# Transformer layer with gated linear attention, convolution branch and gated feed-forward

A Trainium2 kernel in Tile, and a series of changes to it. Each change is traced through the code, then its result is given.

The kernel holds features on partitions and tokens along the free dimension, and splits weights and activations into F32R parts `hi` and `lo`, so that `mm3` builds each product from three matmuls, or from two where `wlo` is None. Python generators for the convolution, the attention head and the layer norm are stepped from `tick` between matmul blocks, which interleaves VectorE and ScalarE work with TensorE work. The feed-forward part keeps 28 operand slots and runs 22 units with a seven-product block scheme, then stores `act_d` to DRAM and reloads it for the down projection in two token halves. Wide tiles share one tag of 35 slots, weights pass through three-deep buffers, and small tiles live in the pool `sm`. Tile derives the semaphores from the accesses, and `pin` additionally holds chosen instructions in program order.

## The inputs

The reference program's inputs, by name, type and shape:

~~~text
x: float32 [1, 1024, 1024]
meta_tokens: float32 [16, 1024]
norm_mix_g: float32 [1, 1024]
w_in: float32 [1, 1024, 7184]
w_alpha_up: float32 [1, 16, 512]
b_alpha: float32 [1, 512]
gla_norm_g: float32 [1, 1024]
w_gla_o: float32 [1, 1024, 1024]
conf_dw_w: float32 [1, 31, 1024]
conf_dw_b: float32 [1, 1024]
conf_ln_g: float32 [1, 1024]
conf_ln_b: float32 [1, 1024]
w_conf_o: float32 [1, 1024, 1024]
w_out: float32 [1, 1024, 1024]
norm_ffn_g: float32 [1, 1024]
w_up: float32 [1, 1024, 5632]
ffn_dw_w: float32 [1, 3, 2816]
ffn_dw_b: float32 [1, 2816]
w_down: float32 [1, 2816, 1024]
final_norm_g: float32 [1024]
~~~

## The kernel

This version passes the check below.

~~~python
from collections import deque
from contextlib import ExitStack
import numpy as np
import concourse.bass as bass
import concourse.tile as tile
from concourse import mybir
from concourse.masks import make_identity
F32 = mybir.dt.float32
F32R = mybir.dt.float32r
U8 = mybir.dt.uint8
AF = mybir.ActivationFunctionType
ALU = mybir.AluOpType
P = 128
D = 1024
KT = D // P
SEQ = 1024
META = 16
L = SEQ + META
T0 = META - 2
LQ = L - T0
HEADS = 4
DVH = 256
CH = 128
NCH = SEQ // CH
TAU = 16.0
CONV_K = 31
DFF = 2816
FT = DFF // P
G = 2
RMS_EPS = 1e-6
LN_EPS = 1e-5
SLOT = 1056
CHUNKS_S = [(0, 256), (256, 392), (648, 392)]
CHUNKS_L = [(0, 348), (348, 346), (694, 346)]
HT = 516
QT = HT // 2
HEADS_UP = 4
CHUNKS_H = [(0, QT), (QT, QT), (HT, QT), (HT + QT, LQ - HT - QT)]
CHUNKS_Q = [(0, 342), (342, 342), (684, 342)]
BANDS = [64, 32, 16]
FINE = [8, 4, 2, 1]
PV = {}
_o = 0
for _n, _w in [("mix_g", KT), ("b_alpha", HEADS), ("gla_g", KT), ("dw_w", KT * CONV_K), ("dw_b", KT),
               ("ln_g", KT), ("ln_b", KT), ("ffn_g", KT), ("fdw_w", FT * 3), ("fdw_b", FT), ("fin_g", KT)]:
    PV[_n] = _o
    _o += _w
NPV = _o
def level_masks():
    m = np.zeros((P, len(FINE), CH), np.float32)
    j, i = np.arange(P)[:, None], np.arange(P)[None, :]
    for n, s in enumerate(FINE):
        m[:, n] = (j // (2 * s) == i // (2 * s)) & (j % (2 * s) < s) & (i % (2 * s) >= s)
    return m.reshape(P, -1)
def build(ctx, tc, xT, w_mix, w_o3, w_up, w_dn, w_au, pvec, masks, outT):
    nc = tc.nc
    V, S, PO, PE = nc.vector, nc.scalar, nc.gpsimd, nc.tensor
    cst = ctx.enter_context(tc.tile_pool(name="cst", bufs=1))
    slots = ctx.enter_context(tc.tile_pool(name="slots", bufs=35))
    wraw = ctx.enter_context(tc.tile_pool(name="wraw", bufs=3))
    wspl = ctx.enter_context(tc.tile_pool(name="wspl", bufs=3))
    sm = ctx.enter_context(tc.tile_pool(name="sm", bufs=2))
    uid = [0]
    banks = {}
    def open_banks(**pools):
        if "stack" in banks:
            banks["stack"].close()
            banks.clear()
        banks["stack"] = ExitStack()
        for name, (bufs, width) in pools.items():
            uid[0] += 1
            pool = tc.tile_pool(name=f"{name}_{uid[0]}", bufs=bufs, space=bass.MemoryType.PSUM)
            banks[name] = (banks["stack"].enter_context(pool), width)
    dr = ctx.enter_context(tc.tile_pool(name="dr", bufs=1, space=bass.MemoryType.DRAM))
    def slot(dt=F32, nm="s"):
        uid[0] += 1
        return slots.tile([P, SLOT], dt, tag="slot", name=f"{nm}_{uid[0]}")
    def bank(name):
        uid[0] += 1
        pool, width = banks[name]
        return pool.tile([P, width], F32, tag=name, name=f"{name}_{uid[0]}")
    def psum():
        return bank("prod")[:, :512] if "prod" in banks else bank("mm")
    def psumg():
        return bank("prod")[:, :512] if "prod" in banks else bank("g")
    open_banks(mm=(4, 512), g=(4, 512))
    def small(shape, tag, dt=F32, bufs=None):
        uid[0] += 1
        return sm.tile(shape, dt, tag=tag, name=f"{tag}_{uid[0]}", bufs=bufs)
    def tmp512():
        return small([P, 516], "t512", bufs=6)
    pv = cst.tile([P, NPV], F32, name="pv")
    ones = cst.tile([P, P], F32, name="ones")
    V.memset(ones, 1.0 / D)
    ident = cst.tile([P, P], F32, name="ident")
    make_identity(nc, ident)
    msk = cst.tile([P, len(FINE) * CH], U8, name="msk")
    Pt = cst.tile([P, SEQ], F32, name="Pt")
    PO.memset(Pt, 0.0)
    wau = cst.tile([P, 512], F32R, name="wau")
    nhalf = cst.tile([P, NCH + 1], F32, name="nhalf")
    V.memset(nhalf, -0.5)
    nba = cst.tile([P, HEADS], F32, name="nba")
    def pcol(name, i):
        return pv[:, PV[name] + i : PV[name] + i + 1]
    epsr = cst.tile([P, 1], F32, name="epsr")
    V.memset(epsr, RMS_EPS)
    epsl = cst.tile([P, 1], F32, name="epsl")
    V.memset(epsl, LN_EPS)
    def exp_ln_tables():
        tc.keep_in_program_order(S.preload_act_table_set("natural_log_exp_and_others"))
    def load_alpha(src):
        with tc.high_priority(offset=10000):
            raw = wraw.tile([P, 1024], F32, tag="raw", name="wr_a")
            hl = wspl.tile([P, 1024], F32R, tag="hi", name="wh_a")
            nc.sync.dma_start(raw, src)
            S.activation(hl, raw, AF.Copy)
            lo, full = (t.rearrange("p (k n) -> p k n", n=P)[:, :, 96:112] for t in (hl, raw))
            V.tensor_tensor(lo, full, lo.bitcast(F32), op=ALU.subtract)
        return hl, None
    def pin(ins):
        if rate["pinned"]:
            tc.keep_in_program_order(ins)
    def load_raw(src):
        uid[0] += 1
        raw = wraw.tile([P, 1024], F32, tag="raw", name=f"wr_{uid[0]}")[:, : src.shape[-1]]
        nc.sync.dma_start(raw, src)
        return raw
    def split_w(raw, eng=None):
        uid[0] += 1
        n = raw.shape[-1]
        hi = wspl.tile([P, 1024], F32R, tag="hi", name=f"wh_{uid[0]}")[:, :n]
        lo = wspl.tile([P, 1024], F32R, tag="lo", name=f"wl_{uid[0]}")[:, :n]
        pin(S.activation(hi, raw, AF.Copy))
        (eng or V).tensor_tensor(lo, raw, hi.bitcast(F32), op=ALU.subtract)
        return hi, lo
    def load_w(src, eng=None, ahead=4000):
        with tc.high_priority(offset=ahead):
            raw = load_raw(src)
            if eng is not PO:
                return split_w(raw, eng)
            uid[0] += 1
            hi = wspl.tile([P, 1024], F32R, tag="hi", name=f"wh_{uid[0]}")
            lo = wspl.tile([P, 1024], F32R, tag="lo", name=f"wl_{uid[0]}")
            pin(S.activation(lo, raw, AF.Copy, scale=-1.0))
            pin(S.activation(hi, raw, AF.Copy))
            nc.gpsimd.dma_start(lo, src, accum_op=ALU.add)
            return hi, lo
    def mm3(out, whi, wlo, pairs, cols, first=True, last=True):
        n = len(pairs)
        c0, c1 = cols
        if wlo is None:
            for k, (wk, (hi, lo)) in enumerate(pairs):
                PE.matmul(out, whi[:, wk], hi[:, c0:c1], start=k == 0, stop=False)
                PE.matmul(out, whi[:, wk], lo[:, c0:c1], start=False, stop=k == n - 1)
            return
        for k, (wk, (hi, lo)) in enumerate(pairs):
            PE.matmul(out, whi[:, wk], hi[:, c0:c1], start=first and k == 0, stop=False)
            PE.matmul(out, whi[:, wk], lo[:, c0:c1], start=False, stop=False)
            PE.matmul(out, wlo[:, wk], hi[:, c0:c1], start=False, stop=last and k == n - 1)
    def operand(t, n=2 * HT, eng=None):
        hi, lo = slot(F32R, "oph"), slot(F32R, "opl")
        split(t[:, :n], hi[:, :n], lo[:, :n], eng)
        return hi, lo
    def block(w, act, chunks, off, evac, mid=None):
        whi, wlo = w
        if mid:
            pts = [psum()[:, :n] for _, n in chunks]
            for k in range(KT):
                for (c0, n), pt in zip(chunks, pts):
                    mm3(pt, whi, wlo, [(slice(k * P, (k + 1) * P), act[k])], (off + c0, off + c0 + n), k == 0, k == KT - 1)
            rate["pinned"] = True
            mid()
            for (c0, n), pt in zip(chunks, pts):
                pin(evac(pt, c0, n))
            rate["pinned"] = False
            return
        pairs = [(slice(k * P, (k + 1) * P), act[k]) for k in range(KT)]
        for c0, n in chunks:
            pt = psum()
            mm3(pt[:, :n], whi, wlo, pairs, (off + c0, off + c0 + n))
            evac(pt[:, :n], c0, n)
            tick()
    def blocks_by_chunk(items, act):
        ws = [next_w() for _ in items]
        for c in range(len(items[0][0])):
            for (whi, wlo), (chunks, off, evac) in zip(ws, items):
                c0, n = chunks[c]
                pairs = [(slice(k * P, (k + 1) * P), act[k]) for k in range(KT)]
                pt = psum()
                mm3(pt[:, :n], whi, wlo, pairs, (off + c0, off + c0 + n))
                evac(pt[:, :n], c0, n)
    def split(src, hi, lo, eng=None):
        pin(S.activation(hi, src, AF.Copy))
        (eng or V).tensor_tensor(lo, src, hi.bitcast(F32), op=ALU.subtract)
    def rsqrt_from(pt, out, n, eps, tmp):
        ms, a, _ = tmp
        V.tensor_scalar(ms, pt, eps, None, op0=ALU.add)
        S.activation(a, ms, AF.Ln)
        S.activation(a, a, AF.Exp, scale=-0.5)
        V.tensor_tensor(out, a, a, op=ALU.mult)
        V.scalar_tensor_tensor(out, out, -0.5, ms, op0=ALU.mult, op1=ALU.mult)
        V.scalar_tensor_tensor(out, out, 1.5, a, op0=ALU.add, op1=ALU.mult)
    def chunk_tmps(n):
        return [tmp512()[:, :n] for i in range(2)] + [None]
    conv_q, gla_q, ln_q = deque(), deque(), deque()
    rate = {"conv": 0.0, "gla": 0.0, "ln": 0.0, "conv_due": 0.0, "gla_due": 0.0, "ln_due": 0.0, "ahead": 10000, "pinned": False}
    def step(q):
        while q:
            if next(q[0], None) is not None:
                return
            q.popleft()
    def tick():
        for name, q in (("gla", gla_q), ("conv", conv_q), ("ln", ln_q)):
            rate[name + "_due"] = min(rate[name + "_due"] + rate[name], 64.0) if q else 0.0
            while rate[name + "_due"] >= 1.0 and q:
                step(q)
                rate[name + "_due"] -= 1.0
    def drain(q):
        while q:
            step(q)
    exp_ln_tables()
    xs = [slot(nm="x") for _ in range(KT)]
    u = [(slot(F32R, "uh"), slot(F32R, "ul")) for _ in range(KT)]
    for ci, (c0, n) in enumerate(CHUNKS_S):
        with tc.high_priority(offset=(20000, 9500, 9000)[ci]):
            for k in range(KT):
                nc.sync.dma_start(xs[k][:, c0 : c0 + n], xT[k, :, c0 : c0 + n])
        if ci == 0:
            nc.scalar.dma_start(pv, pvec)
    for c0, n in CHUNKS_S:
        pt = psumg()
        for k in range(0, KT, 2):
            xa, xb = (xs[k + e][:, c0 : c0 + n] for e in range(2))
            sa, sb = tmp512(), tmp512()
            S.activation(sa[:, :n], xa, AF.Square)
            if c0:
                S.activation(sb[:, :n], xb, AF.Square)
            else:
                V.tensor_tensor(sb[:, :n], xb, xb, op=ALU.mult)
            V.tensor_tensor(sa[:, :n], sa[:, :n], sb[:, :n], op=ALU.add)
            PE.matmul(pt[:, :n], ones, sa[:, :n], start=(k == 0), stop=(k == KT - 2))
        rs = tmp512()
        rsqrt_from(pt[:, :n], rs[:, :n], n, RMS_EPS, chunk_tmps(n))
        for k in range(KT):
            xc = xs[k][:, c0 : c0 + n]
            V.scalar_tensor_tensor(xc, xc, pcol("mix_g", k), rs[:, :n], op0=ALU.mult, op1=ALU.mult)
            split(xc, u[k][0][:, c0 : c0 + n], u[k][1][:, c0 : c0 + n], PO if k % 2 else V)
    NB_A, NB_Q, NB_K, NB_V, NB_R, NB_C1, NB_C2, NB_G, NB_H = 0, 1, 5, 9, 17, 25, 33, 41, 49
    order = [NB_A]
    for h in range(HEADS):
        order += [NB_Q + h, NB_K + h, NB_V + 2 * h, NB_V + 2 * h + 1]
        for i in (2 * h, 2 * h + 1):
            order += [NB_C2 + i, NB_C1 + i]
        if h:
            order += [NB_R + 2 * h - 2, NB_R + 2 * h - 1]
    order += [NB_G + i for i in range(8)] + [NB_R + 6, NB_R + 7] + [NB_H + i for i in range(8)]
    seq = [w_mix[i] for i in order]
    w_alpha = seq[0]
    seq += [w_o3[i] for i in range(16)]
    seq += [w_o3[16 + i] for _ in range(2) for i in range(8)]
    wq = deque()
    wpos = [0]
    def prefetch(n):
        while wpos[0] < len(seq) and len(wq) < n:
            src = seq[wpos[0]]
            wq.append(load_alpha(src) if src is w_alpha else load_w(src, PO if wpos[0] < 51 else V, rate["ahead"]))
            wpos[0] += 1
    def next_w(ahead=1):
        prefetch(ahead + 1)
        return wq.popleft()
    y_d = [dr.tile([P, LQ], F32, name=f"y_d{i}") for i in range(KT)]
    og_d = [dr.tile([P, LQ], F32, name=f"og_d{i}") for i in range(KT)]
    gg_d = [dr.tile([P, LQ], F32, name=f"gg_d{i}") for i in range(KT)]
    gc_d = [dr.tile([P, LQ], F32, name=f"gc_d{i}") for i in range(KT)]
    a_sb = slot(F32R, "a")
    def ev_a(pt, c0, n):
        sl = slice(c0, c0 + n)
        S.activation(a_sb[:, sl], pt, AF.Copy)
        V.tensor_tensor(a_sb[32:48, sl], pt[32:48], a_sb[32:48, sl].bitcast(F32), op=ALU.subtract)
    def copy_ev(dst, scale=1.0):
        return lambda pt, c0, n: S.activation(dst[:, c0 : c0 + n], pt, AF.Copy, scale=scale)
    q, k = slot(nm="q"), slot(nm="k")
    blocks_by_chunk([(CHUNKS_S, 0, ev_a), ([(max(a - T0, 0), n - (0 if a else T0)) for a, n in CHUNKS_S], T0,
                                           copy_ev(q, float(P) ** -0.5)), (CHUNKS_S, 0, copy_ev(k))], u)
    rate["ahead"] = 4000
    rate["pinned"] = True
    wraw_a = slot(nm="wau")
    nc.sync.dma_start(wraw_a[:, :512], w_au)
    pin(S.activation(wau, wraw_a[:, :512], AF.Copy))
    V.tensor_tensor(wau[64:80, :], wraw_a[64:80, :512], wau[64:80, :].bitcast(F32), op=ALU.subtract)
    mraw = slot(nm="mraw")
    nc.sync.dma_start(mraw[:, : len(FINE) * CH], masks)
    pin(V.tensor_copy(msk, mraw[:, : len(FINE) * CH]))
    V.tensor_scalar(nba, pv[:, PV["b_alpha"] : PV["b_alpha"] + HEADS], -1.0, None, op0=ALU.mult)
    rate["pinned"] = False
    def log_alpha(h):
        r = slot(nm="r")
        l = slot(nm="l")
        nb = slot(nm="nb")
        for c0, n in CHUNKS_L:
            pt = psumg()
            PE.matmul(pt[:, :n], wau[:, h * P : (h + 1) * P], a_sb[:, c0 : c0 + n], start=True, stop=True)
            S.activation(r[:, c0 : c0 + n], pt[:, :n], AF.Relu, bias=nba[:, h : h + 1], scale=-1.0)
            S.activation(l[:, c0 : c0 + n], pt[:, :n], AF.Abs, bias=pcol("b_alpha", h))
        S.activation(l[:, :L], l[:, :L], AF.Exp, scale=-1.0)
        S.activation(l[:, :L], l[:, :L], AF.Ln, bias=1.0)
        for c0, n in [(0, META)] + [(META + i * CH, CH) for i in range(NCH)]:
            V.tensor_tensor_scan(nb[:, c0 : c0 + n], r[:, c0 : c0 + n], l[:, c0 : c0 + n], initial=0.0,
                                 op0=ALU.add, op1=ALU.add)
        return nb
    ysum = slot(nm="ysum")
    def conv(i, c):
        y = slot(nm="y")
        V.tensor_scalar(y[:, :LQ], c[:, 0:LQ], pcol("dw_w", i * CONV_K), pcol("dw_b", i), op0=ALU.mult, op1=ALU.add)
        yield 1
        for j in range(1, CONV_K):
            V.scalar_tensor_tensor(y[:, :LQ], c[:, j : j + LQ], pcol("dw_w", i * CONV_K + j), y[:, :LQ],
                                   op0=ALU.mult, op1=ALU.add)
            yield 1
        nc.sync.dma_start(y_d[i], y[:, :LQ])
        if i == 0:
            PO.tensor_copy(ysum[:, :LQ], y[:, :LQ])
        else:
            PO.tensor_tensor(ysum[:, :LQ], ysum[:, :LQ], y[:, :LQ], op=ALU.add)
        yield 1
    def c_pair(i):
        sg = slot(nm="sg")
        c = slot(nm="c")
        PO.memset(c[:, 0:META], 0.0)
        block(next_w(), u, CHUNKS_L, 0,
              lambda pt, c0, n: S.activation(sg[:, c0 : c0 + n], pt, AF.Sigmoid))
        block(next_w(), u, CHUNKS_L, 0,
              lambda pt, c0, n: V.tensor_tensor(c[:, META + c0 : META + c0 + n], pt, sg[:, c0 : c0 + n], op=ALU.mult))
        conv_q.append(conv(i, c))
    def gla(h, q, k, vt):
        nb = log_alpha(h)
        yield 1
        kx = k[:, META : META + SEQ]
        qx = q[:, 1 : 1 + SEQ]
        nx = nb[:, META : META + SEQ]
        np_ = nb[:, META - 1 : META - 1 + SEQ]
        vtok = [slot(nm="vt"), slot(nm="vt")]
        vmeta = small([16, DVH], "vmeta", bufs=1)
        pt = psumg()
        for d in range(2):
            PE.transpose(pt[:16, d * P : (d + 1) * P], vt[d][:, :META], ident)
        S.activation(vmeta, pt[:16, :DVH], AF.Copy)
        for c2 in range(4):
            pt = psumg()
            for e in range(2):
                for d in range(2):
                    t0 = META + (2 * c2 + e) * CH
                    PE.transpose(pt[:, e * DVH + d * P : e * DVH + (d + 1) * P], vt[d][:, t0 : t0 + CH], ident)
            S.activation(vtok[c2 // 2][:, (c2 % 2) * 512 : (c2 % 2) * 512 + 512], pt, AF.Copy)
            yield 1
        def vc(c):
            return vtok[c // 4][:, (c % 4) * DVH : (c % 4 + 1) * DVH]
        nx3 = nx.rearrange("p (c t) -> p c t", t=CH)
        dec = small([P, NCH], "dec")
        S.activation(dec, nx3[:, :, CH - 1 : CH].rearrange("p c t -> p (c t)"), AF.Exp, scale=-1.0 / TAU)
        kd = slot(nm="kd")
        kd3 = kd[:, :SEQ].rearrange("p (c t) -> p c t", t=CH)
        V.tensor_tensor(kd3, nx3[:, :, CH - 1 : CH].broadcast_to([P, NCH, CH]), nx3, op=ALU.subtract)
        S.activation(kd[:, :SEQ], kd[:, :SEQ], AF.Exp, scale=-1.0 / TAU)
        V.tensor_tensor(kd[:, :SEQ], kd[:, :SEQ], kx, op=ALU.mult)
        km = small([P, 32], "km", bufs=1)
        V.tensor_tensor(km[:, 0:16], nb[:, 15:16].broadcast_to([P, 16]), nb[:, 0:16], op=ALU.subtract)
        V.tensor_tensor(km[:, 16:31], nb[:, 14:15].broadcast_to([P, 15]), nb[:, 0:15], op=ALU.subtract)
        S.activation(km[:, 0:31], km[:, 0:31], AF.Exp, scale=-1.0 / TAU)
        V.tensor_tensor(km[:, 0:16], km[:, 0:16], k[:, 0:16], op=ALU.mult)
        V.tensor_tensor(km[:, 16:31], km[:, 16:31], k[:, 0:15], op=ALU.mult)
        qe = small([P, 2], "qe")
        V.memset(qe, 0.0)
        V.tensor_copy(qe[:, 1:2], q[:, LQ - 1 : LQ])
        yield 1
        def level(s):
            kv = kx.rearrange("p (b t) -> p b t", t=2 * s)
            qv = qx.rearrange("p (b t) -> p b t", t=2 * s)
            nv = nx.rearrange("p (b t) -> p b t", t=2 * s)
            pv_ = np_.rearrange("p (b t) -> p b t", t=2 * s)
            E = slot(nm="E")
            Ev = E[:, :SEQ].rearrange("p (b t) -> p b t", t=2 * s)
            ref = nv[:, :, s - 1 : s].broadcast_to([P, SEQ // (2 * s), s])
            V.tensor_tensor(Ev[:, :, 0:s], ref, nv[:, :, 0:s], op=ALU.subtract)
            PO.tensor_tensor(Ev[:, :, s : 2 * s], pv_[:, :, s : 2 * s], ref, op=ALU.subtract)
            S.activation(E[:, :SEQ], E[:, :SEQ], AF.Exp, scale=-1.0 / TAU)
            V.tensor_tensor(Ev[:, :, 0:s], Ev[:, :, 0:s], kv[:, :, 0:s], op=ALU.mult)
            PO.tensor_tensor(Ev[:, :, s : 2 * s], Ev[:, :, s : 2 * s], qv[:, :, s : 2 * s], op=ALU.mult)
            return E
        Pc = Pt.rearrange("p (c t) -> p c t", t=CH)
        def band(s, X):
            pt = psumg()
            w = NCH * s
            for c in range(NCH):
                for b in range(64 // s):
                    t0 = c * CH + 2 * s * b
                    PE.matmul(pt[2 * s * b : 2 * s * b + s, c * s : (c + 1) * s], X[:, t0 : t0 + s],
                              X[:, t0 + s : t0 + 2 * s], start=True, stop=True)
            for b in range(64 // s):
                p0 = 2 * s * b
                src = pt[p0 : p0 + s, :w].rearrange("p (c t) -> p c t", t=s)
                dst = Pc[p0 : p0 + s, :, p0 + s : p0 + 2 * s]
                if b % 2:
                    S.activation(dst, src, AF.Copy)
                else:
                    V.tensor_copy(dst, src)
        def right(t, s):
            return t.rearrange("p (b t) -> p b t", t=2 * s)[:, :, s : 2 * s]
        def fine(n, s, lt, rt):
            pt = psumg()
            half = CH // 2
            for c in range(NCH):
                sl = slice(c * CH, (c + 1) * CH)
                PE.matmul(pt[:, c * half : (c + 1) * half].rearrange("p (b t) -> p b t", t=s), lt[:, sl],
                          right(rt[:, sl], s), start=True, stop=True)
            mk = right(msk[:, n * CH : (n + 1) * CH], s).rearrange("p (o b) t -> p o b t", o=1)
            V.copy_predicated(
                Pc.rearrange("p c (b t) -> p c b t", t=2 * s)[:, :, :, s : 2 * s],
                mk.broadcast_to([P, NCH, half // s, s]),
                pt.rearrange("p (c b t) -> p c b t", t=s, b=half // s))
        x64 = level(64)
        kdT = slot(nm="kdT")
        for c4 in range(2):
            pt = psumg()
            for e in range(4):
                c = c4 * 4 + e
                PE.transpose(pt[:, e * P : (e + 1) * P], kd[:, c * CH : (c + 1) * CH], ident)
            S.activation(kdT[:, c4 * 512 : c4 * 512 + 512], pt, AF.Copy)
            yield 1
        x32 = level(32)
        pm = psumg()
        PE.matmul(pm[:15, 0:1], km[:, 16:31], q[:, 0:1], start=True, stop=True)
        PE.transpose(pm[:16, P : 2 * P], km[:, 0:16], ident)
        pms = small([16, 2], "pms")
        V.memset(pms, 0.0)
        V.tensor_copy(pms[:15, 0:1], pm[:15, 0:1])
        kmT = small([16, P], "kmT", bufs=1)
        S.activation(kmT, pm[:16, P : 2 * P], AF.Copy)
        yield 1
        band(64, x64)
        yield 1
        x16 = level(16)
        yield 1
        band(32, x32)
        po = psumg()
        PE.matmul(po[:, :DVH], kmT, vmeta, start=True, stop=True)
        st = small([P, DVH], "st", bufs=4)
        V.tensor_copy(st, po[:, :DVH])
        ss = small([P, NCH + 1], "ss")
        V.memset(ss, 1.0)
        yield 1
        x = level(8)
        yield 1
        band(16, x16)
        yield 1
        for n, s in enumerate(FINE[:-1]):
            nxt = level(FINE[n + 1]) if n < 2 else None
            yield 1
            fine(n, s, x, x)
            x = nxt
            yield 1
        qd = slot(nm="qd")
        S.activation(qd[:, :SEQ], np_, AF.Exp, scale=-1.0 / TAU)
        V.memset(qd[:, :SEQ].rearrange("p (c t) -> p c t", t=CH)[:, :, 0:1], 1.0)
        V.tensor_tensor(qd[:, :SEQ], qd[:, :SEQ], qx, op=ALU.mult)
        fine(3, 1, kx, qx)
        yield 1
        o = [slot(nm="o"), slot(nm="o")]
        sts = [st]
        def advance(c):
            kv_ps = psumg()
            PE.matmul(kv_ps[:, :DVH], kdT[:, c * CH : (c + 1) * CH], vc(c), start=True, stop=True)
            st2 = small([P, DVH], "st", bufs=4)
            V.scalar_tensor_tensor(st2, sts[-1], dec[:, c : c + 1], kv_ps[:, :DVH], op0=ALU.mult, op1=ALU.add)
            sts.append(st2)
        def output(c):
            op = psumg()
            PE.matmul(op[:, :DVH], qd[:, c * CH : (c + 1) * CH], sts[c], start=True, stop=False)
            PE.matmul(op[:, :DVH], Pt[:, c * CH : (c + 1) * CH], vc(c), start=False, stop=True)
            oc = o[c // 4][:, (c % 4) * DVH : (c % 4 + 1) * DVH]
            S.activation(oc, op[:, :DVH], AF.Copy)
            junk = tmp512()[:, :DVH]
            S.activation(junk, op[:, :DVH], AF.Square, accum_out=ss[:, c : c + 1])
        for c in range(NCH + 2):
            if c >= 2:
                output(c - 2)
            if c < NCH:
                advance(c)
            yield 1
        om_ps = psumg()
        PE.matmul(om_ps[:2, :DVH], pms, vmeta, start=True, stop=False)
        PE.matmul(om_ps[:2, :DVH], qe, sts[NCH], start=False, stop=True)
        om = tmp512()[:2, :DVH]
        junk = tmp512()[:, :DVH]
        S.activation(om, om_ps[:2, :DVH], AF.Copy)
        S.activation(junk[:2, :], om, AF.Square, accum_out=ss[:2, NCH : NCH + 1])
        rst = small([P, NCH + 1], "rst")
        V.tensor_scalar(rst, ss, 1.0 / DVH, RMS_EPS, op0=ALU.mult, op1=ALU.add)
        PO.tensor_tensor(rst, rst, nhalf[:, : NCH + 1], op=ALU.pow)
        for c in range(NCH):
            oc = o[c // 4][:, (c % 4) * DVH : (c % 4 + 1) * DVH]
            V.tensor_scalar(oc, oc, rst[:, c : c + 1], None, op0=ALU.mult)
        V.tensor_scalar(om, om, rst[:2, NCH : NCH + 1], None, op0=ALU.mult)
        yield 1
        yield 1
        for d in range(2):
            og = slot(nm="og")
            gcol = pcol("gla_g", 2 * h + d)
            for c4 in range(2):
                pt = psumg()
                for e in range(4):
                    PE.transpose(pt[:, e * P : (e + 1) * P], o[c4][:, e * DVH + d * P : e * DVH + (d + 1) * P], ident)
                S.activation(og[:, 1 + c4 * 512 : 1 + c4 * 512 + 512], pt, AF.Copy, scale=gcol)
            pt = psumg()
            PE.transpose(pt[:, 0:2], om[:, d * P : (d + 1) * P], ident[:2, :2])
            S.activation(og[:, 0 : LQ : LQ - 1], pt[:, 0:2], AF.Copy, scale=gcol)
            ogs[2 * h + d] = og
            yield 1
    ogs = {}
    def r_block(i):
        og = ogs.pop(i)
        sr = slot(nm="sr")
        def ev(pt, c0, n):
            sl = slice(c0, c0 + n)
            S.activation(sr[:, sl], pt, AF.Silu)
            PO.tensor_tensor(og[:, sl], og[:, sl], sr[:, sl], op=ALU.mult)
        block(next_w(), u, CHUNKS_Q, T0, ev)
        nc.sync.dma_start(og_d[i], og[:, :LQ])
    rate["conv"], rate["gla"] = 2.2, 1.35
    for h in range(HEADS):
        vt = [slot(nm="vT"), slot(nm="vT")]
        if h:
            q, k = slot(nm="q"), slot(nm="k")
            block(next_w(), u, CHUNKS_Q, T0, copy_ev(q, float(P) ** -0.5))
            block(next_w(), u, CHUNKS_L, 0, copy_ev(k))
        for d in range(2):
            block(next_w(), u, CHUNKS_L, 0, copy_ev(vt[d]))
        c_pair(2 * h)
        c_pair(2 * h + 1)
        drain(gla_q)
        if h:
            for i in (2 * h - 2, 2 * h - 1):
                r_block(i)
        gla_q.append(gla(h, q, k, vt))
    ys = [None] * KT
    def layer_norm():
        for i in range(KT):
            ys[i] = slot(nm="yr")
            nc.sync.dma_start(ys[i][:, :LQ], y_d[i])
        m = slot(nm="mean")
        for c0, n in CHUNKS_Q:
            pt = psumg()
            PE.matmul(pt[:, :n], ones, ysum[:, c0 : c0 + n], start=True, stop=True)
            S.activation(m[:, c0 : c0 + n], pt[:, :n], AF.Copy)
        yield 1
        sums = [slot(nm="s2a"), slot(nm="s2b")]
        for i in range(KT):
            V.tensor_tensor(ys[i][:, :LQ], ys[i][:, :LQ], m[:, :LQ], op=ALU.subtract)
            acc = sums[i % 2]
            if i < 2:
                S.activation(acc[:, :LQ], ys[i][:, :LQ], AF.Square)
            else:
                q2 = slot(nm="q2")
                S.activation(q2[:, :LQ], ys[i][:, :LQ], AF.Square)
                (V if i % 2 else PO).tensor_tensor(acc[:, :LQ], acc[:, :LQ], q2[:, :LQ], op=ALU.add)
            yield 1
        exp_ln_tables()
        for c0, n in CHUNKS_Q:
            pt = psumg()
            PE.matmul(pt[:, :n], ones, sums[0][:, c0 : c0 + n], start=True, stop=False)
            PE.matmul(pt[:, :n], ones, sums[1][:, c0 : c0 + n], start=False, stop=True)
            rsqrt_from(pt[:, :n], m[:, c0 : c0 + n], n, LN_EPS, chunk_tmps(n))
            yield 1
        for i in range(KT):
            V.tensor_tensor(ys[i][:, :LQ], ys[i][:, :LQ], m[:, :LQ], op=ALU.mult)
            S.activation(ys[i][:, :LQ], ys[i][:, :LQ], AF.Silu, bias=pcol("ln_b", i), scale=pcol("ln_g", i))
            yield 1
    def gate_block(dst, mid=None):
        t = slot(nm="gate")
        block(next_w(), u, CHUNKS_Q, T0,
              lambda pt, c0, n: S.activation(t[:, c0 : c0 + n], pt, AF.Sigmoid), mid)
        nc.sync.dma_start(dst, t[:, :LQ])
    def reload(src, nm):
        t = slot(nm=nm)
        nc.sync.dma_start(t[:, :LQ], src)
        return t
    def split_all(raws):
        out = []
        def part(c0, n):
            for j, raw in enumerate(raws):
                if not c0:
                    out.append((slot(F32R, "sh"), slot(F32R, "sl")))
                hi, lo = out[j]
                split(raw[:, c0 : c0 + n], hi[:, c0 : c0 + n], lo[:, c0 : c0 + n])
        def rest():
            for c0, n in CHUNKS_Q[1:]:
                part(c0, n)
        return out, lambda: part(*CHUNKS_Q[0]), rest
    for i in range(KT):
        gate_block(gg_d[i])
    drain(gla_q)
    for i in (6, 7):
        r_block(i)
    drain(conv_q)
    ln_q.append(layer_norm())
    rate["ln"] = 1.1
    for i in range(KT):
        if i == KT - 2:
            drain(ln_q)
            ogr = [reload(og_d[j], "ogr") for j in range(KT)]
            ogp, ogp_first, ogp_rest = split_all(ogr)
        gate_block(gc_d[i], ogp_first if i == KT - 1 else None)
    rate["pinned"] = True
    ogp_rest()
    open_banks(prod=(4, 1024))
    br = []
    for i in range(KT):
        rate["ahead"] = 4000 if i else 0
        rate["pinned"] = i == 0
        gg = reload(gg_d[i], "gg")
        if i == KT - 1:
            cfp, cfp_first, cfp_rest = split_all(ys)
        block(next_w(), ogp, CHUNKS_Q, 0,
              lambda pt, c0, n: V.tensor_tensor(gg[:, c0 : c0 + n], pt, gg[:, c0 : c0 + n], op=ALU.mult), cfp_first if i == KT - 1 else None)
        br.append(gg)
    rate["pinned"] = True
    cfp_rest()
    mg = [[], []]
    for i in range(KT):
        rate["ahead"] = 4000 if i else 0
        rate["pinned"] = i == 0
        gc = reload(gc_d[i], "gc")
        if i % 2 == 0:
            for half in mg:
                half.append((slot(F32R, "mh"), slot(F32R, "ml")))
        def ev(pt, c0, n):
            sl = slice(c0, c0 + n)
            d0 = (i % 2) * HT + c0 % HT
            hi, lo = mg[c0 // HT][i // 2]
            V.tensor_tensor(gc[:, sl], pt, gc[:, sl], op=ALU.mult)
            V.tensor_tensor(gc[:, sl], gc[:, sl], br[i][:, sl], op=ALU.add)
            split(gc[:, sl], hi[:, d0 : d0 + n], lo[:, d0 : d0 + n])
        block(next_w(), cfp, CHUNKS_H, 0, ev)
    def pair_cols(t, c0, n):
        return t[:, : 2 * HT].rearrange("p (k t) -> p k t", t=HT)[:, :, c0 : c0 + n]
    h1_d = [dr.tile([P, LQ], F32, name=f"h1_d{i}") for i in range(KT)]
    un = [[], []]
    exp_ln_tables()
    def normalise(hf, hh, chunks, sums):
        width = chunks[-1][0] + chunks[-1][1]
        un[hf] = [slot(nm="un") for _ in range(KT // 2)]
        rs = tmp512()
        for (c0, n), sq in zip(chunks, sums):
            pt = psumg()[:, :n]
            PE.matmul(pt, ones, sq[:, :n], start=True, stop=True)
            rsqrt_from(pt, rs[:, c0 : c0 + n], n, RMS_EPS, chunk_tmps(n))
            yield 1
        for j in (0, 1, 2, 3):
            if width < HT:
                V.memset(pair_cols(un[hf][j], width, HT - width), 0.0)
            for e in range(2):
                V.scalar_tensor_tensor(pair_cols(un[hf][j], 0, width)[:, e], pair_cols(hh[j], 0, width)[:, e],
                                       pcol("ffn_g", 2 * j + e), rs[:, :width], op0=ALU.mult, op1=ALU.mult)
            if hf == 0:
                yield 1
                (B11 if j < 2 else B21).append(operand(un[0][j], eng=PO))
            yield 1
    due, B11, B21 = None, [], []
    for hf in range(2):
        hh = [slot(nm="hh") for _ in range(KT // 2)]
        width = min(HT, LQ - hf * HT)
        for i in range(KT):
            nc.sync.dma_start(pair_cols(hh[i // 2], 0, width)[:, i % 2], xT[i, :, T0 + hf * HT : T0 + hf * HT + width])
        chunks = [(c0 - hf * HT, n) for c0, n in CHUNKS_H[2 * hf : 2 * hf + 2]]
        sums = [tmp512() for _ in chunks]
        for i in range(KT):
            whi, wlo = next_w()
            for c, (c0, n) in enumerate(chunks):
                pt = psum()[:, :n]
                for k in range(KT):
                    a0 = (k % 2) * HT + c0
                    mm3(pt, whi, wlo, [(slice(k * P, (k + 1) * P), mg[hf][k // 2])], (a0, a0 + n), k == 0, k == KT - 1)
                h = pair_cols(hh[i // 2], c0, n)[:, i % 2]
                V.tensor_tensor(h, pt, h, op=ALU.add)
                if i == 0:
                    S.activation(sums[c][:, :n], h, AF.Square)
                else:
                    sq = tmp512()
                    S.activation(sq[:, :n], h, AF.Square)
                    (V if i == KT - 1 else PO).tensor_tensor(sums[c][:, :n], sums[c][:, :n], sq[:, :n], op=ALU.add)
            nc.sync.dma_start(h1_d[i][:, hf * HT : hf * HT + width], pair_cols(hh[i // 2], 0, width)[:, i % 2])
            for _ in range(2 * hf):
                next(due, None)
        due = normalise(hf, hh, chunks, sums)
    act_d = [dr.tile([P, 2 * SEQ], F32, name=f"act_d{j}") for j in range(FT // 2)]
    def unit_weights(f):
        with tc.high_priority(offset=0 if f < 2 else 4000):
            r1, r2 = load_raw(w_up[f]), load_raw(w_up[FT + f])
            w1 = None if f < HEADS_UP else split_w(r1)
            a11, a12, a21, a22 = r1[:, :512], r1[:, 512:], r2[:, :512], r2[:, 512:]
            s1, s2 = Pt[:, 512:], Pt[:, :512]
            PO.tensor_tensor(s1, a21, a22, op=ALU.add)
            PO.tensor_tensor(s2, s1, a11, op=ALU.subtract)
            PO.tensor_tensor(a11, a11, a21, op=ALU.subtract)
            PO.tensor_tensor(a12, a12, s2, op=ALU.subtract)
            if f < HEADS_UP:
                w34, w21 = split_w(r1), split_w(Pt)
            else:
                w21, w34 = split_w(Pt), split_w(r1, PO)
            return w1, w21, w34, split_w(a22)
    def product(w, c0, op):
        pt = bank("prod")
        whi, wlo = w
        for q in range(2):
            for k in range(4):
                hi, lo = op[k // 2]
                a0 = (k % 2) * HT + q * QT
                mm3(pt[:, q * 512 : q * 512 + QT], whi, wlo, [(slice(c0 + k * P, c0 + (k + 1) * P), (hi, lo))],
                    (a0, a0 + QT), k == 0, k == 3)
        return pt.rearrange("p (q t) -> p q t", t=512)[:, :, :QT]
    def halves(t):
        return t.rearrange("p (q t) -> p q t", t=QT)
    def unit_head(w1):
        a = slot(nm="fa")
        p1 = halves(a[:, HT : 2 * HT])
        S.activation(p1, product(w1, 0, B11), AF.Copy)
        V.tensor_tensor(halves(a[:, :HT]), product(w1, 512, B21), p1, op=ALU.add)
        return p1, a
    def unit_products(ws, head):
        w1, w21, w34, w2 = ws
        t2, t3, t4 = (halves(tmp512()[:, :HT]) for _ in range(3))
        b = slot(nm="fb")
        if head:
            p1, a = head
            p3 = product(w34, 512, B22)
            p5 = product(w21, 512, T[1])
            p7 = product(w34, 0, T[3])
            V.tensor_tensor(t2, product(w21, 0, T[2]), p1, op=ALU.add)
        else:
            p1 = halves(tmp512()[:, :HT])
            a = slot(nm="fa")
            S.activation(p1, product(w1, 0, B11), AF.Copy)
            V.tensor_tensor(t2, product(w21, 0, T[2]), p1, op=ALU.add)
            V.tensor_tensor(halves(a[:, :HT]), product(w1, 512, B21), p1, op=ALU.add)
            p5 = product(w21, 512, T[1])
            p3 = p7 = None
        a1, b0, b1 = (halves(t[:, c : c + HT]) for t, c in ((a, HT), (b, 0), (b, HT)))
        V.tensor_tensor(t4, p5, t2, op=ALU.add)
        V.tensor_tensor(t3, p7 if head else product(w34, 0, T[3]), t2, op=ALU.add)
        V.tensor_tensor(b1, p5, t3, op=ALU.add)
        V.tensor_tensor(a1, p3 if head else product(w34, 512, B22), t4, op=ALU.add)
        V.tensor_tensor(b0, product(w2, 0, T[4]), t3, op=ALU.add)
        return a, b, slot(nm="fy")
    def unit_tail(f, a, b, y):
        V.tensor_scalar(y[:, :SEQ], a[:, 0:SEQ], pcol("fdw_w", 3 * f), pcol("fdw_b", f), op0=ALU.mult, op1=ALU.add)
        for j in (1, 2):
            V.scalar_tensor_tensor(y[:, :SEQ], a[:, j : j + SEQ], pcol("fdw_w", 3 * f + j), y[:, :SEQ],
                                   op0=ALU.mult, op1=ALU.add)
        S.activation(y[:, :SEQ], y[:, :SEQ], AF.Silu)
        V.tensor_tensor(y[:, :SEQ], y[:, :SEQ], b[:, 2 : 2 + SEQ], op=ALU.mult)
        (nc.gpsimd if f == FT - 1 else nc.sync).dma_start(act_d[f // 2][:, f % 2 * SEQ : (f % 2 + 1) * SEQ], y[:, :SEQ])
        return y
    heads = [unit_head(load_w(w_up[0]))]
    for _ in due:
        pass
    heads += [unit_head(load_w(w_up[f])) for f in range(1, HEADS_UP)]
    w = slice(0, 2 * HT)
    ws = [unit_weights(0)]
    def minus(eng, out, x, y):
        eng.tensor_tensor(out[:, w], x[:, w], y[:, w], op=ALU.subtract)
    (p0, p1, q0, q1), (r0, r1, t0, t1) = un
    minus(V, p0, r0, p0)
    B22 = [operand(t0)]
    minus(V, p1, r1, p1)
    B22.append(operand(t1))
    minus(PO, r0, t0, r0)
    T = {1: [operand(p0), operand(p1)]}
    minus(PO, r1, t1, r1)
    minus(V, p0, t0, p0)
    minus(V, p1, t1, p1)
    T[3] = [operand(r0), operand(r1, eng=PO)]
    T[2] = [operand(p0), operand(p1, eng=PO)]
    minus(V, q0, q0, p0)
    minus(V, q1, q1, p1)
    T[4] = [operand(q0), operand(q1, eng=PO)]
    ws.append(unit_weights(1))
    for f in range(FT):
        if 0 < f < FT - 1:
            ws.append(unit_weights(f + 1))
        w = ws.pop(0)
        if f == FT - 1:
            heads.append(unit_head(w[0]))
        done = unit_products(w, heads.pop(0) if heads else None)
        if f < FT - 1:
            last_y = unit_tail(f, *done)
    def load_act(hf, j):
        raw = slot(nm="ar")
        src = act_d[j].rearrange("p (e t) -> p e t", t=SEQ)[:, :, hf * 512 : (hf + 1) * 512]
        nc.gpsimd.dma_start(raw[:, :1024].rearrange("p (e t) -> p e t", t=512), src)
        return operand(raw, 1024, PO if hf == 0 and j in (8, 9) else V)
    on_pool = (1, 4)
    pieces = [(0, 8), (8, 16), (16, FT)]
    groups = [(0, 1), (2, 3), (4, 5), (6,), (7,)]
    seq[:] = [w_dn[n][:, a * P : b * P] for _ in range(2) for ns in groups for a, b in pieces for n in ns]
    wpos[0] = len(order)
    seq[:0] = [None] * len(order)
    def finish(hf, c0, cn, h2, pt):
        rs = tmp512()[:, :cn]
        rsqrt_from(pt, rs, cn, RMS_EPS, chunk_tmps(cn))
        yield 1
        for m in range(KT):
            h = h2[m // 2][:, (m % 2) * 512 + c0 : (m % 2) * 512 + c0 + cn]
            if m in on_pool:
                PO.tensor_tensor(h, h, rs, op=ALU.mult)
            else:
                V.scalar_tensor_tensor(h, h, pcol("fin_g", m), rs, op0=ALU.mult, op1=ALU.mult)
            if m % 2:
                t0 = hf * 512 + c0
                src = h2[m // 2][:, :1024].rearrange("p (e t) -> p e t", t=512)[:, :, c0 : c0 + cn]
                (nc.sync if m % 4 == 1 else nc.scalar).dma_start(
                    outT[m - 1 : m + 1, :, t0 : t0 + cn].rearrange("e p t -> p e t"), src)
            yield 1
    rate["ahead"], rate["pinned"] = 0, True
    acts = []
    for j in range(FT // 2):
        if j == FT // 2 - 1:
            hi, lo = slot(F32R, "oph"), slot(F32R, "opl")
            for e, y in enumerate((last_y, unit_tail(FT - 1, *done))):
                h = slice(e * 512, (e + 1) * 512)
                split(y[:, :512], hi[:, h], lo[:, h])
            acts.append((hi, lo))
            break
        acts.append(load_act(0, j))
        if j in (1, 5, 9):
            prefetch(len(wq) + 1)
    open_banks(mm=(4, 512), g=(4, 512))
    due = iter(())
    exp_ln_tables()
    for hf in range(2):
        if hf:
            acts = [load_act(hf, j) for j in range(FT // 2)]
        h2 = [slot(nm="h2") for _ in range(KT // 2)]
        chunks = [(0, 256), (256, 256)] if hf else [(0, 512)]
        stats = [psumg()[:, :cn] for _, cn in chunks]
        odd = [None] * len(chunks)
        def column(n):
            return h2[n // 2][:, (n % 2) * 512 : (n % 2) * 512 + 512]
        def rows(pt, n, piece, w, c0, cn):
            for f in range(*pieces[piece]):
                a0 = (f % 2) * 512 + c0
                mm3(pt, w[0], w[1], [(slice(f % 8 * P, (f % 8 + 1) * P), acts[f // 2])], (a0, a0 + cn),
                    f == 0, f == FT - 1)
        def collect(pt, n, c0, cn):
            h = column(n)
            V.tensor_tensor(h[:, c0 : c0 + cn], pt, h[:, c0 : c0 + cn], op=ALU.add)
            for c, (s0, sn) in enumerate(chunks):
                if c0 <= s0 and s0 + sn <= c0 + cn:
                    sq = tmp512()[:, :sn]
                    S.activation(sq, h[:, s0 : s0 + sn], AF.Square)
                    if n in (0, 2, 4):
                        odd[c] = sq
                    else:
                        if n < 6:
                            V.tensor_tensor(sq, sq, odd[c], op=ALU.add)
                        PE.matmul(stats[c], ones, sq, start=n == 1, stop=n == KT - 1)
            if n in on_pool:
                S.activation(h, h, AF.Copy, scale=pcol("fin_g", n))
        for ns in groups:
            for n in ns:
                nc.sync.dma_start(column(n), h1_d[n][:, 2 + hf * 512 : 2 + (hf + 1) * 512])
            if ns == (KT - 1,):
                ws = [next_w(2) for _ in pieces]
                for ci, (c0, cn) in enumerate(chunks):
                    pt = psum()[:, :cn]
                    for piece in range(len(pieces)):
                        rows(pt, KT - 1, piece, ws[piece], c0, cn)
                    collect(pt, KT - 1, c0, cn)
                    if ci + 1 < len(chunks):
                        for _ in finish(hf, c0, cn, h2, stats[ci]):
                            pass
            else:
                pts = [psum() for _ in ns]
                for piece in range(len(pieces)):
                    for pt, n in zip(pts, ns):
                        rows(pt, n, piece, next_w(2), 0, 512)
                for pt, n in zip(pts, ns):
                    collect(pt, n, 0, 512)
            rate["ahead"], rate["pinned"] = 4000, False
            for _ in range(3 * len(ns)):
                next(due, None)
        for _ in due:
            pass
        due = finish(hf, *chunks[-1], h2, stats[-1])
    for _ in due:
        pass
    banks["stack"].close()
def blocks(w):
    k, n = w.shape
    return w.reshape(k // P, P, n // P, P).transpose(2, 1, 0, 3).reshape(n // P, P, k)
def kernel(**inputs):
    import concourse.bacc as bacc
    from concourse.bass_utils import run_bass_kernel_spmd
    a = {k: np.asarray(v) for k, v in inputs.items()}
    f = lambda n: a[n][0]
    xT = np.concatenate([a["meta_tokens"], a["x"][0]], axis=0).T.reshape(KT, P, L)
    w_in = f("w_in")
    wa = np.zeros((D, P), w_in.dtype)
    w_au = np.zeros((P, 512), w_in.dtype)
    for p in range(0, P, 32):
        wa[:, p : p + 16] = w_in[:, 3072:3088]
        w_au[p : p + 16] = f("w_alpha_up")
    w_mix = blocks(np.concatenate([wa, w_in[:, :3072], w_in[:, 3088:]], axis=1))
    w_o3 = np.concatenate([blocks(f("w_gla_o")), blocks(f("w_conf_o")), blocks(f("w_out"))], axis=0)
    w_up = blocks(f("w_up"))
    w_dn = blocks(f("w_down"))
    cols = lambda v: v.reshape(-1, P).T
    taps = lambda w: w.T.reshape(-1, P, w.shape[0]).transpose(1, 0, 2).reshape(P, -1)
    pvec = np.concatenate([
        cols(f("norm_mix_g")), cols(f("b_alpha")), cols(f("gla_norm_g")), taps(f("conf_dw_w")), cols(f("conf_dw_b")),
        cols(f("conf_ln_g")), cols(f("conf_ln_b")), cols(f("norm_ffn_g")), taps(f("ffn_dw_w")), cols(f("ffn_dw_b")),
        cols(a["final_norm_g"])], axis=1)
    arrays = {"xT": xT, "w_mix": w_mix, "w_o3": w_o3, "w_up": w_up, "w_dn": w_dn, "w_au": w_au,
              "pvec": pvec, "masks": level_masks()}
    arrays = {k: np.ascontiguousarray(v) for k, v in arrays.items()}
    nc = bacc.Bacc("TRN2", target_bir_lowering=False, num_devices=1)
    args = [nc.dram_tensor(f"in_{k}", v.shape, mybir.dt.from_np(v.dtype), kind="ExternalInput").ap()
            for k, v in arrays.items()]
    outT = nc.dram_tensor("outT", (KT, P, SEQ), F32, kind="ExternalOutput").ap()
    with tile.TileContext(nc) as tc, ExitStack() as ctx:
        build(ctx, tc, *args, outT)
    r = run_bass_kernel_spmd(nc, [{f"in_{k}": v for k, v in arrays.items()}], core_ids=[0])
    got = np.asarray(r.results[0]["outT"])
    return np.ascontiguousarray(got.reshape(D, SEQ).T).reshape(1, SEQ, D)
~~~

## The check

Each version is built for the chip and then run in the instruction-level simulator with its race detector on. The run must end, and the outputs must be finite and agree with the reference within bounds. A version can fail by a data race (a PSUM bank conflict among them), a semaphore race, a deadlock, NaN or inf, wrong values, a read of memory that it has not written, or a refusal by the build. The simulator fills memory that was never written with NaN and refuses most reads of bytes that still belong to an earlier tile. Tile gives a tile its slot at its first write; tiles of one tag take their slots in the order in which the code first writes them, while other ready work may be reordered; a deadlock over slots is found when the kernel is built.

## Change 1, to the kernel above

~~~diff
--- before.py
+++ after.py
@@ -34,7 +34,7 @@
 CHUNKS_L = [(0, 348), (348, 346), (694, 346)]
 HT = 516
 QT = HT // 2
-HEADS_UP = 4
+HEADS_UP = 6
 CHUNKS_H = [(0, QT), (QT, QT), (HT, QT), (HT + QT, LQ - HT - QT)]
 CHUNKS_Q = [(0, 342), (342, 342), (684, 342)]
 BANDS = [64, 32, 16]
@@ -161,6 +161,12 @@
     def operand(t, n=2 * HT, eng=None):
         hi, lo = slot(F32R, "oph"), slot(F32R, "opl")
         split(t[:, :n], hi[:, :n], lo[:, :n], eng)
+        return hi, lo
+    def operand_by_dma(t, n=2 * HT):
+        hi, lo = slot(F32R, "oph"), slot(F32R, "opl")
+        S.activation(hi[:, :n], t[:, :n], AF.Copy)
+        S.activation(lo[:, :n], t[:, :n], AF.Copy, scale=-1.0)
+        nc.gpsimd.dma_start(lo[:, :n], t[:, :n], accum_op=ALU.add)
         return hi, lo
     def block(w, act, chunks, off, evac, mid=None):
         whi, wlo = w
@@ -761,10 +767,10 @@
         V.tensor_tensor(y[:, :SEQ], y[:, :SEQ], b[:, 2 : 2 + SEQ], op=ALU.mult)
         (nc.gpsimd if f == FT - 1 else nc.sync).dma_start(act_d[f // 2][:, f % 2 * SEQ : (f % 2 + 1) * SEQ], y[:, :SEQ])
         return y
-    heads = [unit_head(load_w(w_up[0]))]
+    heads = [unit_head(load_w(w_up[0], PO))]
     for _ in due:
         pass
-    heads += [unit_head(load_w(w_up[f])) for f in range(1, HEADS_UP)]
+    heads += [unit_head(load_w(w_up[f], PO)) for f in range(1, HEADS_UP)]
     w = slice(0, 2 * HT)
     ws = [unit_weights(0)]
     def minus(eng, out, x, y):
@@ -774,16 +780,16 @@
     B22 = [operand(t0)]
     minus(V, p1, r1, p1)
     B22.append(operand(t1))
-    minus(PO, r0, t0, r0)
     T = {1: [operand(p0), operand(p1)]}
-    minus(PO, r1, t1, r1)
+    minus(V, r0, t0, r0)
+    minus(V, r1, t1, r1)
+    T[3] = [operand_by_dma(r0), operand_by_dma(r1)]
     minus(V, p0, t0, p0)
     minus(V, p1, t1, p1)
-    T[3] = [operand(r0), operand(r1, eng=PO)]
-    T[2] = [operand(p0), operand(p1, eng=PO)]
+    T[2] = [operand_by_dma(p0), operand_by_dma(p1)]
     minus(V, q0, q0, p0)
     minus(V, q1, q1, p1)
-    T[4] = [operand(q0), operand(q1, eng=PO)]
+    T[4] = [operand_by_dma(q0), operand_by_dma(q1)]
     ws.append(unit_weights(1))
     for f in range(FT):
         if 0 < f < FT - 1:
~~~

The change raises HEADS_UP from four to six, loads the head weights through the PO path of load_w, and builds T[2], T[3] and T[4] with a new operand_by_dma. Two things are to be checked: whether six fa tiles, the operands and the fb and fy of a unit fit together in the 35 slots, and whether each lo in operand_by_dma ends as its source minus hi.

`heads` starts with unit 0 and continues over `range(1, HEADS_UP)`, so six `fa` tiles are written before the unit loop. B11, B21, B22 and T[1] to T[4] are seven pairs of operands. Each operand takes an `oph` and an `opl`, which makes 28 slots, and all are read again up to unit 21. That is 34 slots. In unit 0 the write of `b1` gives `fb` the 35th.

`unit_tail` then first writes `y` in `V.tensor_scalar(y[:, :SEQ], a[:, 0:SEQ]`, so `fy` needs a 36th. Unit 0's `fa` is last read by the multiply-adds that write `y`, and its `fb` by the product into `y`. The other five `fa` wait for their own tails, whose `fb` and `fy` follow this `fy` in the tag's order. The operands wait for unit 21. Every holder therefore waits on `fy`, and `fy` waits on a holder.

In `operand_by_dma`, `scale=-1.0` leaves minus `hi` in `lo`, and the accumulating DMA, ordered behind that copy, adds `t`. The values are right, but the slots close a circle.

Verdict: it deadlocks.

Result: the version deadlocked.

~~~text
DeadlockException: Deadlock detected!
Tile fy_1155_10781 (needed by I-10782, InstTensorScalarPtr from kernel.py::762) is waiting for a slot of tag 'slot' of pool 'slots' (bufs=35); all of that tag's slots are held by fa_1077_10162, fa_1093_10259, fa_1098_10319, fa_1103_10379, fa_1108_10439, fa_1113_10499, fb_1149_10649, oph_1033_9738, oph_1041_9809, oph_1049_9880, oph_1057_9951, oph_1121_10573, oph_1123_10578, oph_1125_10582, oph_1127_10586, oph_1129_10592, oph_1131_10597, oph_1133_10604, oph_1135_10609, oph_1137_10616, oph_1139_10621, opl_1034_9739, opl_1042_9810, opl_1050_9881, opl_1058_9952, opl_1122_10574, opl_1124_10579, opl_ [cut]
[cut]
~~~

## Change 2, to the kernel above

~~~diff
--- before.py
+++ after.py
@@ -88,7 +88,7 @@
         uid[0] += 1
         return sm.tile(shape, dt, tag=tag, name=f"{tag}_{uid[0]}", bufs=bufs)
     def tmp512():
-        return small([P, 516], "t512", bufs=6)
+        return small([P, 520], "t512", bufs=6)
     pv = cst.tile([P, NPV], F32, name="pv")
     ones = cst.tile([P, P], F32, name="ones")
     V.memset(ones, 1.0 / D)
@@ -162,6 +162,12 @@
         hi, lo = slot(F32R, "oph"), slot(F32R, "opl")
         split(t[:, :n], hi[:, :n], lo[:, :n], eng)
         return hi, lo
+    def operand_by_dma(t, n=2 * HT):
+        hi, lo = slot(F32R, "oph"), slot(F32R, "opl")
+        pin(S.activation(hi[:, :n], t[:, :n], AF.Copy))
+        pin(S.activation(lo[:, :n], t[:, :n], AF.Copy, scale=-1.0))
+        nc.gpsimd.dma_start(lo[:, :n], t[:, :n], accum_op=ALU.add)
+        return hi, lo
     def block(w, act, chunks, off, evac, mid=None):
         whi, wlo = w
         if mid:
@@ -204,7 +210,7 @@
     def chunk_tmps(n):
         return [tmp512()[:, :n] for i in range(2)] + [None]
     conv_q, gla_q, ln_q = deque(), deque(), deque()
-    rate = {"conv": 0.0, "gla": 0.0, "ln": 0.0, "conv_due": 0.0, "gla_due": 0.0, "ln_due": 0.0, "ahead": 10000, "pinned": False}
+    rate = {"conv": 0.0, "gla": 0.0, "ln": 0.0, "conv_due": 0.0, "gla_due": 0.0, "ln_due": 0.0, "ahead": 10000, "pinned": False, "by_dma": 51}
     def step(q):
         while q:
             if next(q[0], None) is not None:
@@ -264,7 +270,7 @@
     def prefetch(n):
         while wpos[0] < len(seq) and len(wq) < n:
             src = seq[wpos[0]]
-            wq.append(load_alpha(src) if src is w_alpha else load_w(src, PO if wpos[0] < 51 else V, rate["ahead"]))
+            wq.append(load_alpha(src) if src is w_alpha else load_w(src, PO if wpos[0] < rate["by_dma"] else V, rate["ahead"]))
             wpos[0] += 1
     def next_w(ahead=1):
         prefetch(ahead + 1)
@@ -798,13 +804,16 @@
         raw = slot(nm="ar")
         src = act_d[j].rearrange("p (e t) -> p e t", t=SEQ)[:, :, hf * 512 : (hf + 1) * 512]
         nc.gpsimd.dma_start(raw[:, :1024].rearrange("p (e t) -> p e t", t=512), src)
-        return operand(raw, 1024, PO if hf == 0 and j in (8, 9) else V)
+        if hf == 0 and j < 5:
+            return operand_by_dma(raw, 1024)
+        return operand(raw, 1024)
     on_pool = (1, 4)
     pieces = [(0, 8), (8, 16), (16, FT)]
     groups = [(0, 1), (2, 3), (4, 5), (6,), (7,)]
     seq[:] = [w_dn[n][:, a * P : b * P] for _ in range(2) for ns in groups for a, b in pieces for n in ns]
     wpos[0] = len(order)
     seq[:0] = [None] * len(order)
+    rate["by_dma"] = len(order) + 3
     def finish(hf, c0, cn, h2, pt):
         rs = tmp512()[:, :cn]
         rsqrt_from(pt, rs, cn, RMS_EPS, chunk_tmps(cn))
~~~

The change widens t512 tiles to 520 columns, builds five acts with operand_by_dma, and lets rate["by_dma"] send the first three w_dn pieces through the PO path of load_w. Two things are to be checked: whether those pieces have the full width of the hi and lo that load_w writes there, and whether operand_by_dma's pinned copies and accumulating DMA can always proceed and leave raw minus hi in lo.

`order` has 57 entries, so `wpos[0]` restarts at 57 and `rate["by_dma"]` becomes 60. Indices 57, 58 and 59 take the PO path: `w_dn[0]` and `w_dn[1]` of piece (0, 8), and `w_dn[0]` of (8, 16). Each is 8 × 128 = 1024 columns, the full width of that path's `hi` and `lo`. The 768-column pieces start at index 61 and go to `split_w`, which slices to `n`.

For each `j < 5` the accumulating DMA needs the load of `raw` and two pinned copies, all earlier in code order, so no wait points forward. Unit 21's products need nothing from this loop and free the 28 operands and the weight buffers that the three prefetched pieces take. Ten acts at three tiles, plus `fa`, `fb` and `last_y`, are 33 of 35 slots, and each `raw` is freed after its split or its accumulating DMA, neither of which needs the last act's three tiles. `lo` holds minus `hi`, the DMA adds `raw`, and `rows` waits for its completion.

A `t512` tile of 520 columns is 2080 bytes; 516 columns were 2064, padded to 2080. The pool `sm` does not grow.

Verdict: it passes the check.

Result: the version passed the check.

## Change 3, to the kernel above

~~~diff
--- before.py
+++ after.py
@@ -88,7 +88,7 @@
         uid[0] += 1
         return sm.tile(shape, dt, tag=tag, name=f"{tag}_{uid[0]}", bufs=bufs)
     def tmp512():
-        return small([P, 516], "t512", bufs=6)
+        return small([P, 520], "t512", bufs=6)
     pv = cst.tile([P, NPV], F32, name="pv")
     ones = cst.tile([P, P], F32, name="ones")
     V.memset(ones, 1.0 / D)
@@ -370,10 +370,32 @@
         S.activation(km[:, 0:31], km[:, 0:31], AF.Exp, scale=-1.0 / TAU)
         V.tensor_tensor(km[:, 0:16], km[:, 0:16], k[:, 0:16], op=ALU.mult)
         V.tensor_tensor(km[:, 16:31], km[:, 16:31], k[:, 0:15], op=ALU.mult)
+        pm = psumg()
+        PE.matmul(pm[:15, 0:1], km[:, 16:31], q[:, 0:1], start=True, stop=True)
+        PE.transpose(pm[:16, P : 2 * P], km[:, 0:16], ident)
+        pms = small([16, 2], "pms")
+        V.memset(pms, 0.0)
+        V.tensor_copy(pms[:15, 0:1], pm[:15, 0:1])
         qe = small([P, 2], "qe")
         V.memset(qe, 0.0)
         V.tensor_copy(qe[:, 1:2], q[:, LQ - 1 : LQ])
-        yield 1
+        kmT = small([16, P], "kmT", bufs=1)
+        S.activation(kmT, pm[:16, P : 2 * P], AF.Copy)
+        po = psumg()
+        PE.matmul(po[:, :DVH], kmT, vmeta, start=True, stop=True)
+        st = small([P, DVH], "st", bufs=3)
+        V.tensor_copy(st, po[:, :DVH])
+        ss = small([P, NCH + 1], "ss")
+        V.memset(ss, 1.0)
+        yield 1
+        kdT = slot(nm="kdT")
+        for c4 in range(2):
+            pt = psumg()
+            for e in range(4):
+                c = c4 * 4 + e
+                PE.transpose(pt[:, e * P : (e + 1) * P], kd[:, c * CH : (c + 1) * CH], ident)
+            S.activation(kdT[:, c4 * 512 : c4 * 512 + 512], pt, AF.Copy)
+            yield 1
         def level(s):
             kv = kx.rearrange("p (b t) -> p b t", t=2 * s)
             qv = qx.rearrange("p (b t) -> p b t", t=2 * s)
@@ -507,14 +529,14 @@
         for d in range(2):
             og = slot(nm="og")
             gcol = pcol("gla_g", 2 * h + d)
+            pt = psumg()
+            PE.transpose(pt[:, 0:2], om[:, d * P : (d + 1) * P], ident[:2, :2])
+            S.activation(og[:, 0 : LQ : LQ - 1], pt[:, 0:2], AF.Copy, scale=gcol)
             for c4 in range(2):
                 pt = psumg()
                 for e in range(4):
                     PE.transpose(pt[:, e * P : (e + 1) * P], o[c4][:, e * DVH + d * P : e * DVH + (d + 1) * P], ident)
                 S.activation(og[:, 1 + c4 * 512 : 1 + c4 * 512 + 512], pt, AF.Copy, scale=gcol)
-            pt = psumg()
-            PE.transpose(pt[:, 0:2], om[:, d * P : (d + 1) * P], ident[:2, :2])
-            S.activation(og[:, 0 : LQ : LQ - 1], pt[:, 0:2], AF.Copy, scale=gcol)
             ogs[2 * h + d] = og
             yield 1
     ogs = {}
~~~

The change adds early copies of the pm, pms, kmT, st, ss and kdT code to gla, keeps the later ones, widens t512, and writes og's end columns first. Two things are to be checked: whether the requests for tag st, with bufs=3 and bufs=4, give one pool that holds all live states, and whether the later kdT, kmT, pms and ss get buffers and reach their readers complete.

The added lines request `st = small([P, DVH], "st", bufs=3)`, and `small` passes that on to `sm.tile` with the tag `st`. Further down in the same `gla`, after `band(32, x32)`, the kept line requests `st = small([P, DVH], "st", bufs=4)`, and `advance` also asks for four. A tag stands for one group of slots, and `bufs` is the number in that group. Tiles under one tag may differ in width, but the group cannot have both three and four slots. Head 0's generator, stepped from `tick`, makes the request for three first and then reaches the conflicting one for four, where the build has to refuse.

The later `kdT`, `pms` and `kmT` are requested before that line without a conflict, since each repeats the count of its early copy: 35, 2 and 1. `ss`, with two, would follow. The closures read the rebound names, and the later lines write all 1024 columns of `kdT` and set all of `pms`. Slots are assigned only on leaving the context, so the clash over `st` is met first.

Verdict: the build refuses it.

Result: the version was refused by the build.

~~~text
AssertionError: In a pool, same tags must have the same bufs, align_bytes and offset, but bufs 4 != 3 or align_bytes 32 != 32 or offset None != None for st
  line 217, in tick: step(q)
  line 210, in step: if next(q[0], None) is not None:
  line 470, in gla: st = small([P, DVH], "st", bufs=4)
  line 89, in small: return sm.tile(shape, dt, tag=tag, name=f"{tag}_{uid[0]}", bufs=bufs)
~~~
